# A change to a kernel

A Trainium2 kernel in raw Bass. Each change is traced through the code before it is run; then its result is given, and at the end why.

## The inputs

From the reference program:

~~~python
D_MODEL = 1024
BATCH = 1
SEQ = 512
DEPTH = 1
DEC_BATCH = 8
DEC_SEQ = 1
PAST_LEN = 4096
PAGE_SIZE = 128
CHUNK = 128
A_HEADS = 8
A_HEAD_DIM = D_MODEL // A_HEADS
A_WIDTH = A_HEADS * A_HEAD_DIM
B_HEAD_DIM = 64
B_HEADS = D_MODEL // B_HEAD_DIM
B_WIDTH = B_HEADS * B_HEAD_DIM
W_LORA = 64
A_LORA = 64
G_LORA = 128
SHIFT_WIDTH = 3 * B_WIDTH + W_LORA + A_LORA + G_LORA
OFF_U = 0
OFF_V = A_WIDTH
OFF_SHIFT = 2 * A_WIDTH
OFF_GATE_A = OFF_SHIFT + SHIFT_WIDTH
OFF_GATE_B = OFF_GATE_A + D_MODEL
IN_COLS = OFF_GATE_B + D_MODEL
N_GROUPS = 4
EXPERTS_PER_GROUP = 8
N_EXPERTS = N_GROUPS * EXPERTS_PER_GROUP
TOP_K = 2
D_EXPERT = 256
RMS_EPS = 1e-6
LN_EPS = 1e-5
GN_EPS = 64e-5
kernel_name = 'hybrid_sgu_rwkv7_hmoe_step'
~~~

The reference program's inputs, by name, type and shape:

~~~text
x_prompt: float32 [1, 512, 1024]
x_sample: float32 [8, 1, 1024]
state_wkv: float32 [1, 8, 16, 64, 64]
state_shift: float32 [1, 8, 3328]
norm_mix_w: float32 [1, 1024]
w_in: float32 [1, 1024, 7424]
sgu_ln_w: float32 [1, 8, 128]
sgu_ln_b: float32 [1, 8, 128]
sgu_w_s: float32 [1, 8, 128, 128]
sgu_b: float32 [1, 8, 128]
rwkv_mu: float32 [1, 3328]
w_lora_up: float32 [1, 64, 1024]
w_bias: float32 [1, 1024]
a_lora_up: float32 [1, 64, 1024]
a_bias: float32 [1, 1024]
g_lora_up: float32 [1, 128, 1024]
k_k: float32 [1, 1024]
k_a: float32 [1, 1024]
r_k: float32 [1, 16, 64]
lnx_w: float32 [1, 16, 64]
lnx_b: float32 [1, 16, 64]
proj_a: float32 [1, 1024, 1024]
proj_b: float32 [1, 1024, 1024]
w_out: float32 [1, 1024, 1024]
norm_ffn_w: float32 [1, 1024]
router_group: float32 [1, 1024, 4]
router_group_bias: float32 [1, 4]
router_expert: float32 [1, 1024, 32]
router_expert_bias: float32 [1, 32]
moe_w_gate: float32 [1, 32, 1024, 256]
moe_w_up: float32 [1, 32, 1024, 256]
moe_w_down: float32 [1, 32, 256, 1024]
norm_final_w: float32 [1024]
~~~

## The kernel

This version passes the check below. Parts that the changes do not touch are left out, as marked.

~~~python
import math
from collections import namedtuple
from contextlib import ExitStack
import concourse.bass as bass
from concourse import mybir
F32 = mybir.dt.float32
I32 = mybir.dt.int32
ALU = mybir.AluOpType
ACT = mybir.ActivationFunctionType
AX = mybir.AxisListType
P = 128
D = 1024
NK = D // P
TP = 512
TS = 8
T = TP + TS
TH = T // 2
NT = TP // P
HD = 64
NP = D // P
CH = 64
NC = TP // CH
G = 2
GP = NP // G
# ... lines 25 to 48 left out
SETS = 3
# ... lines 50 to 54 left out
    def __init__(self, eng, sem, base=0):
        self.eng, self.sem, self.n, self.base = eng, sem, 0, base
# ... lines 57 to 70 left out
        step.did(eng.scalar_tensor_tensor(out=t, in0=t, scalar=-0.5, in1=x, op0=ALU.mult, op1=ALU.mult))
        step.wait()
        step.did(eng.scalar_tensor_tensor(out=y, in0=t, scalar=1.5, in1=y, op0=ALU.add, op1=ALU.mult))
# ... lines 74 to 79 left out
    start, rows = VEC[name]
# ... lines 81 to 83 left out
    def sem(name):
        sems.append(nc.alloc_semaphore(name))
        return sems[-1]
# ... lines 87 to 95 left out
        step.did(eng.affine_select(out=view, in_=view, compare_op=op, fill=fill, base=base,
                                   pattern=pattern, channel_multiplier=cm))
# ... lines 98 to 111 left out
        rows = m.causal[HD * half:HD * (half + 1), :]
# ... lines 113 to 132 left out
    step.did(eng.scalar_tensor_tensor(out=out, in0=diff[:, :], scalar=mu, in1=cols[:, 1:T + 1],
                                      op0=ALU.mult, op1=ALU.add))
    step.wait()
def first_rows(eng, m, pair, own, sem):
    other = slice(HD, P) if own.start == 0 else slice(0, HD)
    which = own.start // HD
    first = m.cum[own, pair, 0:CH]
    then = m.cum[own, pair, 1:CH + 1]
    eng.tensor_tensor(m.bk[own, pair, own], m.br[own, pair, 0:CH], m.pi[own, pair, :], ALU.mult).then_inc(sem, 1)
    eng.tensor_tensor(m.bk[own, pair, other], m.k[own, pair, 0:CH], m.pi[own, pair, :], ALU.mult).then_inc(sem, 1)
    eng.tensor_tensor(m.L[own, pair, which, 0:CH], m.kk[own, pair, 0:CH], first, ALU.mult).then_inc(sem, 1)
    eng.tensor_tensor(m.L[own, pair, which, CH:P], m.r[own, pair, 0:CH], then, ALU.mult).then_inc(sem, 1)
# ... lines 145 to 187 left out
def product(eng, bank, w, x, first=True, last=True):
# ... lines 189 to 208 left out
def phase_inputs(nc, m, a):
    ctx, sb, ps, sem = open_phase(nc)
    with ctx:
# ... lines 212 to 214 left out
        before = [sb(f"rk_before{e}", [P, T]) for e in range(2)]
        tw = sb("rk_tw", [P, T])
        ta = [sb(f"rk_ta{e}", [P, T]) for e in range(2)]
        carry = sb("rk_carry", [P, NC, CH + 1])
# ... lines 219 to 227 left out
        rows = m.k_flat[:, 0:P]
# ... lines 229 to 239 left out
        s_w = [sem(f"r_w{n}") for n in range(SETS)]
# ... lines 241 to 243 left out
        (s_step, s_prod, s_t1, s_xf, s_sum, s_wsum, s_before, s_mixed, s_zw, s_za, s_tw, s_decay, s_scan, s_rate,
         s_kx, s_kk2, s_rkk, s_ss, s_bo, s_ss_read, s_bo_read, s_za_read, s_bonus, s_ln, s_rn) = (sem("r_" + n) for n in names)
        lo, hi = slice(0, HD), slice(HD, P)
# ... lines 247 to 250 left out
        s_x = [sem(f"t_x{j}") for j in range(NT + 1)]
        s_vec, s_sq, s_ms, s_rstd, s_scaled, s_xt, s_xe, s_zero, s_table, s_vt, s_ve, s_shift, s_ident, s_const = \
            (sem("t_" + n) for n in ("vec", "sq", "ms", "rstd", "scaled", "xt", "xe", "zero", "table", "vt", "ve", "shift",
# ... lines 254 to 256 left out
        s_pi, s_ex, s_norm_used, s_first = (sem("f_" + n) for n in ("pi", "ex", "norm_used", "first"))
# ... lines 258 to 270 left out
        def _(eng):
# ... lines 272 to 281 left out
            eng.wait_ge(s_w[0], 16)
# ... lines 283 to 289 left out
            def rows_of_pair(p):
                eng.wait_ge(s_ex, p + 1)
                eng.wait_ge(s_norm_used, p + 1)
                if p < NP - 1:
                    first_rows(eng, m, p, lo, s_first)
                first_rows(eng, m, p, hi, s_first)
            for s in range(1, RKV_SETS):
                eng.wait_ge(s_w[s % SETS], 16 * (s // SETS) + 16)
# ... lines 298 to 309 left out
        def _(eng):
            for j in range(NT):
                eng.dma_start(x_tile[j], a["x_prompt"][0, j * P:(j + 1) * P, :]).then_inc(s_x[j], 16)
            eng.dma_start(x_tile[NT], a["x_sample"][:, 0, :]).then_inc(s_x[NT], 16)
# ... lines 314 to 319 left out
            def load(s):
                first = OFF_SHIFT + RKV[s % 3] * D + s // 3 * 2 * P
                eng.dma_start(w[:, s % SETS], w_cols(a["w_in"], slice(first, first + 2 * P))).then_inc(s_w[s % SETS], 16)
# ... lines 323 to 340 left out
        def _(eng):
            def turn_x(at, j):
# ... lines 343 to 347 left out
                for h in range(2):
                    if at >= 2:
                        eng.wait_ge(s_xe, 2 * (at - 2) + h + 1)
                    for k in range(4):
                        kk = 4 * h + k
                        last = eng.transpose(psx[2 * (at % 2) + h][:, k * n:(k + 1) * n], x_tile[j][:, kk * P:(kk + 1) * P],
# ... lines 354 to 383 left out
            def low_rank(p):
# ... lines 385 to 390 left out
                for half in range(2):
                    at = slice(half * TH, (half + 1) * TH)
                    zw = eng.matmul(psz[:, half, 0:TH], lw[lo, e, :], m.lora_in[lo, at], start=True, stop=True)
                    za = eng.matmul(pss[:, half, 0:TH], lw[hi, e, :], m.lora_in[hi, at], start=True, stop=True)
                zw.then_inc(s_zw, 1)
                za.then_inc(s_za, 1)
            def head_sums(p):
# ... lines 398 to 403 left out
                for half in range(2):
                    at = slice(half * TH, (half + 1) * TH)
                    for own, other in ((lo, hi), (hi, lo)):
# ... lines 407 to 410 left out
            for s in range(RKV_SETS):
                b, p, sums, ws_done = rkv_blocks(m, w, s), s // 3 * 2, 5 * s, 4 * s
                eng.wait_ge(s_w[s % SETS], 16 * (s // SETS) + 16)
# ... lines 414 to 447 left out
        def _(eng):
            eng.wait_ge(s_zero, 1)
# ... lines 450 to 454 left out
            for j in range(NT + 1):
                n = P if j < NT else TS
                eng.wait_ge(s_x[j], 16)
# ... lines 458 to 463 left out
            for j in range(2, NT):
                eng.activation(x_tile[j], x_tile[j], ACT.Copy, scale=rstd[:, j:j + 1]).then_inc(s_scaled_late, 1)
            def turned(s):
                eng.wait_ge(s_prod, 7 * s + 1)
                if s >= 2:
                    eng.wait_ge(s_mixed, 2 * (s - 2) + 2)
                eng.activation(cols[s % 2][0][:, late], bank_x[:, 0:TH], ACT.Copy).then_inc(s_t1, 1)
            for n in range(2):
                eng.wait_ge(s_lp, n + 1)
                eng.activation(split(xcols[:, n, 1:T + 1]), halves(psl[n]), ACT.Copy).then_inc(s_le, 1)
                if n:
                    turned(0)
                eng.wait_ge(s_xs, n + 1)
                if n == 0:
                    eng.activation(m.lora_in[0:HD, :], xs[0:HD, 0, :], ACT.Tanh).then_inc(s_lora, 1)
                    eng.activation(m.lora_in[HD:P, :], xs[HD:P, 0, :], ACT.Copy).then_inc(s_lora, 1)
# ... lines 480 to 492 left out
            def kept_sums(p):
                eng.wait_ge(s_bo, p + 1)
                eng.activation(split(ta[p % 2][:, :]), halves(psz), ACT.Copy).then_inc(s_bo_read, 1)
# ... lines 496 to 506 left out
            def squares(p):
                eng.wait_ge(s_kx, p + 1)
                eng.activation(at_pair(m.bonus, p), at_pair(m.kk, p), ACT.Square, scale=vec(m, "k_k")[:, p:p + 1])\
# ... lines 510 to 516 left out
            def exponentials(p):
                eng.wait_ge(s_scan, p + 1)
                eng.activation(m.pi[:, p, :], m.cum[:, p, 1:CH + 1], ACT.Exp, scale=-1.0).then_inc(s_pi, 1)
                eng.wait_ge(s_pi, p + 1)
                eng.activation(m.cum[:, p, 0:CH + 1], m.cum[:, p, 0:CH + 1], ACT.Exp).then_inc(s_ex, 1)
            def shifted(s, e):
# ... lines 523 to 529 left out
                eng.activation(m.shift_last[:, :, c], src[:, TP:T + 1], ACT.Copy)
                eng.activation(before[e][:, TP:T], prev[:, c, :], ACT.Copy)
                eng.activation(before[e][:, 1:TP], src[:, 1:TP], ACT.Copy, scale=mu).then_inc(s_before, 1)
            def first_block(s):
                eng.wait_ge(s_prod, 7 * s + 3)
                eng.activation(cols[s % 2][0][:, early], bank_x[:, 0:TH], ACT.Copy).then_inc(s_xf, 1)
            for i in range(NP // 2):
                p, s = 2 * i, 3 * i
                if i:
                    turned(s)
# ... lines 540 to 549 left out
                turned(s + 1)
# ... lines 551 to 555 left out
                turned(s + 2)
                first_block(s + 2)
                exponentials(p)
                exponentials(p + 1)
# ... lines 560 to 571 left out
        def _(eng):
# ... lines 573 to 585 left out
            eng.memset(ms[:, :], 1.0).then_inc(s_zero, 1)
# ... lines 587 to 638 left out
            step = Steps(eng, s_step)
# ... lines 640 to 669 left out
            def key_rows(p):
                s = p // 2 * 3
                mixed(s, p % 2, at_pair(m.kk, p))
                eng.wait_ge(s_mixed, 2 * s + p % 2 + 1)
                eng.sem_inc(s_kx, 1)
            def keys(p):
                eng.wait_ge(s_rate, p + 1)
                step.did(eng.tensor_tensor(at_pair(m.k, p), at_pair(m.k, p), at_pair(m.kk, p), ALU.mult))
                step.did(eng.scalar_tensor_tensor(out=at_pair(m.br, p), in0=ta[p % 2][:, :], scalar=1.0, in1=at_pair(m.kk, p),
# ... lines 679 to 686 left out
            def products(p):
                eng.wait_ge(s_mixed, 2 * (p // 2 * 3 + 1) + p % 2 + 1)
                step.wait()
                for own, other in ((lo, hi), (hi, lo)):
# ... lines 691 to 696 left out
            def scaled(p):
                eng.wait_ge(s_rn, p + 1)
                eng.scalar_tensor_tensor(out=at_pair(m.kk, p), in0=at_pair(m.kk, p), scalar=key[:, 0, p:p + 1],
# ... lines 700 to 760 left out
            eng.wait_ge(s_ex, NP)
            eng.wait_ge(s_norm_used, NP)
            first_rows(eng, m, NP - 1, lo, s_first)
            bonus(p + 1)
def load_uv(eng, m, a, slot, h):
    for n, off in enumerate((OFF_V, 0)):
        eng.dma_start(m.w_uv[:, slot, n], w_cols(a["w_in"], slice(h * P + off, h * P + off + P))).then_inc(m.s_uv[slot], 16)
def phase_chunks(nc, m, a):
    ctx, sb, ps, sem = open_phase(nc)
    with ctx:
        pi, L, bk = m.pi, m.L, m.bk
        bkt = sb("ck_bkt", [P, NP, P])
        wv = sb("ck_wv", [P, NP, 2, HD])
        mbs = [sb(f"ck_mb{n}", [P, NP, P]) for n in range(2)]
        XQ = sb("ck_XQ", [P, NP, 2, CH])
        Vs = [sb(f"ck_V{n}", [P, NP, CH]) for n in range(2)]
        V = Vs[0]
        rh = sb("ck_rh", [P, NP, HD])
        st = sb("ck_st", [P, NP, HD])
        sh = m.lora_in[0:3 * NSH, 0:3 * P].rearrange("r (n c) -> r n c", n=3)
# ... lines 781 to 794 stand in the diff
        NL = len(LEVELS)
        NX = NL + 1
        block = ctx.enter_context(nc.Block())
        def grp(g):
            return slice(g * GP, (g + 1) * GP)
        def b4(ap):
            return ap[:, 0:GP * P].rearrange("p (n c) -> p n c", c=P)
        def b64(ap, at=0):
            return ap[:, at:at + GP * HD].rearrange("p (n c) -> p n c", c=HD)
        lo, hi = slice(0, HD), slice(HD, P)
        HP = GP // 2
        def heads(g):
            for n in range(HP):
                for t in range(2):
                    for own, other in ((lo, hi), (hi, lo)):
                        yield t, n, g * GP + t * HP + n, own, other
        def rows_at(t, lv, own, other):
            return other if t and lv % 2 else own
        def out_r(g, t, n):
            return RB[g][:, t, n * CH:(n + 1) * CH]
        def out_xq(g, t, n):
            return XB[g][:, t, n * 2 * CH:(n + 1) * 2 * CH]
        def out_u(g, t, n):
            return XB[g][:, t, n * HD:(n + 1) * HD]
        def two(ap, width, part=slice(0, HD)):
            return ap[:, :, 0:HP * width].rearrange("p t (n c) -> p t n c", c=width)[:, :, :, part]
        def by_type(ap):
            return ap.rearrange("p (t n) c -> p t n c", t=2)
        def tokens(c):
# ... lines 824 to 835 stand in the diff
            eng.tensor_tensor(bk[rows, :, rows], m.br[rows, :, at], pi[rows, :, :], ALU.mult).then_inc(s_bk, 1)
            eng.tensor_tensor(bk[rows, :, others], m.k[rows, :, at], pi[rows, :, :], ALU.mult).then_inc(s_bk, 1)
        @block.tensor
        def _(eng):
# ... lines 840 to 846 stand in the diff
                    p = g * GP + n
                    for rows, which in ((lo, 0), (hi, 1)):
                        eng.matmul(n_out[rows, n, :], bk[rows, p, rows], L[rows, p, which, :], start=True, stop=True)
                    for rows, others, which in ((lo, hi, 0), (hi, lo, 1)):
                        last = eng.matmul(k_out[others, n, :], bk[rows, p, others], L[rows, p, which, :],
                                          start=True, stop=True)
                last.then_inc(s_eo[g], 1)
            def turn_bk(c, g):
                if c:
                    eng.wait_ge(s_sa[g], c)
                elif g == 1:
                    eng.wait_ge(s_sh_e, 1)
                for n in range(GP):
                    p = g * GP + n
                    last = eng.transpose(b4(XB[g][:, 0])[:, n, :], bk[:, p, :], m.ident[:, :])
                last.then_inc(s_tk[g], 1)
            def turn_v(c, g):
                if c:
                    eng.wait_ge(s_y_e[g], c)
                elif g == 1:
                    eng.wait_ge(s_sv_e, 1)
                for n in range(GP):
                    for own, other in ((lo, hi), (hi, lo)):
                        last = eng.matmul(b64(XB[g][:, 1])[other, n, :], m.v[own, g * GP + n, tokens(c)], m.ident[own, own],
                                          start=True, stop=True)
                last.then_inc(s_tb[g], 1)
            def first_products(c, g):
                eng.wait_ge(s_v1[g], c + 1)
                for t, n, p, own, other in heads(g):
                    last = eng.matmul(b64(RB[g][:, 0])[own, t * HP + n, :], XQ[own, p, 1, :], Vs[0][own, p, :], start=True, stop=True)
                last.then_inc(s_w[g], 1)
                eng.wait_ge(s_lk[g], 2 * c + 2)
                for t, n, p, own, other in heads(g):
                    last = eng.matmul(b64(RB[g][:, 1])[own, t * HP + n, :], Vs[0][own, p, :], XQ[own, p, 1, :], start=True, stop=True)
# ... lines 881 to 889 stand in the diff
                if lv < NL - 1:
                    for t, n, p, own, other in heads(g):
                        at, to = rows_at(t, lv, own, other), rows_at(t, lv + 1, own, other)
                        last = eng.matmul(out_r(g, t, n)[to], XQ[at, p, 1, :], V[at, p, :], start=True, stop=True)
                    last.then_inc(s_w[g], 1)
                if lv == 0:
                    eng.wait_ge(s_bkt[g], c + 1)
                    eng.wait_ge(s_v_e[g], c * 2 + 2)
                if lv in (3, 4):
                    eng.wait_ge(s_rh_e[g], 2 * c + lv - 2)
                for t, n, p, own, other in heads(g):
                    at, to = rows_at(t, lv, own, other), rows_at(t, lv + 1, own, other)
                    if lv < NL - 2:
                        last = eng.matmul(out_xq(g, t, n)[to], V[at, p, :], XQ[at, p, :, :], start=True, stop=True)
                    else:
                        last = eng.matmul(out_xq(g, t, n)[to, 0:CH], V[at, p, :], XQ[at, p, 0, :], start=True, stop=True)
                last.then_inc(s_x[g], 1)
            def old_rhs(c, g):
                eng.wait_ge(s_s0[g], c * 2 + 2)
                for t, n, p, own, other in heads(g):
                    which = 0 if own == lo else 1
                    last = eng.matmul(b64(XB[g][:, 0], GP * HD)[rows_at(t, 1, own, other), t * HP + n, :], L[:, p, which, 0:CH],
                                      wv[:, p, which, :], start=True, stop=True)
                last.then_inc(s_rhs[g], 1)
            def old_y(c, g):
                for n in range(GP):
                    p = g * GP + n
                    eng.matmul(b64(XB[g][:, 1], GP * HD)[lo, n, :], wv[:, p, 0, :], L[:, p, 0, CH:P], start=True, stop=True)
                    last = eng.matmul(b64(XB[g][:, 1], GP * HD)[hi, n, :], wv[:, p, 1, :], L[:, p, 1, CH:P], start=True, stop=True)
                last.then_inc(s_ry[g], 1)
            def corrected(c, g):
                eng.wait_ge(s_rh_e[g], 2 * c + 2)
                eng.wait_ge(s_x_e[g], c * NX + NX)
                for t, n, p, own, other in heads(g):
                    at = rows_at(t, 1, own, other)
                    last = eng.matmul(out_u(g, t, n)[own], XQ[at, p, 0, :], rh[at, p, :], start=True, stop=True)
                last.then_inc(s_u[g], 1)
            def new_state(c, g):
                eng.wait_ge(s_u_e[g], c * 2 + 2)
                for n in range(GP):
                    p = g * GP + n
                    eng.matmul(b64(XB[g][:, 0], GP * HD)[lo, n, :], bkt[:, p, 0:HD], wv[:, p, 0, :], start=True, stop=True)
                    last = eng.matmul(b64(XB[g][:, 0], GP * HD)[hi, n, :], bkt[:, p, HD:P], wv[:, p, 1, :], start=True, stop=True)
                last.then_inc(s_s[g], 1)
            def new_y(c, g):
                mb = mbs[c % 2]
                for n in range(GP):
                    p = g * GP + n
                    eng.matmul(b64(XB[g][:, 1], GP * HD)[lo, n, :], wv[lo, p, 0, :], mb[lo, p, CH:P], start=True, stop=True)
                    last = eng.matmul(b64(XB[g][:, 1], GP * HD)[hi, n, :], wv[hi, p, 1, :], mb[hi, p, CH:P], start=True, stop=True)
                last.then_inc(s_y[g], 1)
            for n in range(3):
                last = eng.transpose(XB[1][0:3 * NSH, 0, n * P:(n + 1) * P],
# ... lines 943 to 947 left out
            for n in range(6):
                for rows in (lo, hi):
                    last = eng.matmul(XB[1][rows, 1, n * HD:(n + 1) * HD],
                                      V[rows, n, :], m.ident[rows, rows], start=True, stop=True)
            last.then_inc(s_sv, 1)
            for c in range(NC):
                for g in range(G):
                    turn_bk(c, g)
                for g in range(G):
                    turn_v(c, g)
                for g in range(G):
                    first_products(c, g)
                for lv in range(NL):
                    for g in range(G):
                        level(c, lv, g)
                if c + 1 < NC:
                    scores(c + 1, 0)
                for g in range(G):
                    corrected(c, g)
                if c + 1 < NC:
                    scores(c + 1, 1)
                for g in range(G):
                    new_state(c, g)
                for g in range(G):
                    new_y(c, g)
            for g in range(G):
                eng.wait_ge(s_st[g], NC)
                for n in range(GP):
                    last = eng.transpose(b4(XB[g][:, 0])[0:HD, n, :], st[:, g * GP + n, :], m.ident[:, :])
                last.then_inc(s_fin, 1)
            x = row_blocks(m.xT, m.xS)
            eng.wait_ge(m.s_uv[0], 32)
            product(eng, m.psv[:, 0], first_v[:, 0:NK // 2, :], x.a11, last=False).then_inc(m.s_hp, 1)
            eng.wait_ge(s_t2, 2 * (NK // 2))
            product(eng, m.psv[:, 1], m.t2_first, x.s2, last=False).then_inc(m.s_hp, 1)
        @block.scalar
        def _(eng):
            def exponentials(c):
                if c > 1:
                    eng.wait_ge(s_bk, c * 4 - 4)
                eng.activation(pi[:, :, :], running(c, 1, CH + 1), ACT.Exp, scale=-1.0).then_inc(s_pi, 1)
                eng.wait_ge(s_pi, c)
                eng.activation(running(c, 0, CH + 1), running(c, 0, CH + 1), ACT.Exp).then_inc(s_px, 1)
            eng.activation(V[:, 1, :].rearrange("p (b n) -> p b n", b=TS), m.lw_sample[:, :, :].rearrange("p n b -> p b n"),
                           ACT.Exp).then_inc(s_lw, 1)
            for n, t in ((0, m.r), (2, m.k), (3, m.v), (4, m.kk), (5, m.br)):
                eng.activation(V[:, n, :].rearrange("p (b n) -> p b n", b=TS), t[:, :, TP:T].rearrange("p n b -> p b n"),
                               ACT.Copy).then_inc(s_lw, 1)
            eng.wait_ge(s_sh, 1)
            eng.activation(sh[:, :, :], XB[1][0:3 * NSH, 0, 0:3 * P].rearrange("r (n c) -> r n c", n=3), ACT.Copy)\
               .then_inc(s_sh_e, 1)
            eng.wait_ge(s_sv, 1)
# ... lines 1000 to 1005 stand in the diff
                    eng.activation(bkt[:, grp(g), :], b4(XB[g][:, 0]), ACT.Copy).then_inc(s_bkt[g], 1)
                for g in range(G):
                    eng.wait_ge(s_tb[g], c + 1)
                    eng.activation(wv[hi, grp(g), 0, :], b64(XB[g][:, 1])[hi], ACT.Copy).then_inc(s_v_e[g], 1)
                    eng.activation(wv[lo, grp(g), 1, :], b64(XB[g][:, 1])[lo], ACT.Copy).then_inc(s_v_e[g], 1)
                    eng.wait_ge(s_x[g], c * NX + 1)
                    eng.activation(XQ[:, grp(g), 1, :], b64(RB[g][:, 1]), ACT.Copy).then_inc(s_x_e[g], 1)
                for g in range(G):
                    if c:
                        eng.wait_ge(s_st[g], c)
                        eng.activation(wv[lo, grp(g), 0, :], st[lo, grp(g), :], ACT.Copy).then_inc(s_s0[g], 1)
                for lv in range(NL):
                    for g in range(G):
                        eng.wait_ge(s_x[g], c * NX + lv + 2)
                        if lv < NL - 2:
                            eng.activation(by_type(XQ[:, grp(g), :, :].rearrange("p n k c -> p n (k c)")),
                                           two(XB[g], 2 * CH, slice(0, 2 * CH)), ACT.Copy).then_inc(s_x_e[g], 1)
# ... lines 1023 to 1036 stand in the diff
        @block.vector
        def _(eng):
            step = Steps(eng, s_step)
            def masked_n(c, g):
                eng.wait_ge(s_eo[g], c + 1)
                eng.tensor_tensor(mbs[c % 2][:, grp(g), :], b4(RB[g][:, 0]),
                                  m.causal[:, :].unsqueeze(1).to_broadcast([P, GP, P]), ALU.mult).then_inc(s_mb[g], 1)
            def masked_k(c, g, rows, which):
                mask = m.causal[:, :].unsqueeze(1).to_broadcast([P, GP, P])
                eng.wait_ge(s_eo[g], c + 1)
                eng.tensor_tensor(L[rows, grp(g), which, :], b4(RB[g][:, 1])[rows], mask[rows], ALU.mult).then_inc(s_lk[g], 1)
            def turned(c, g):
                eng.wait_ge(s_x1[g], c + 1)
                eng.transpose(Vs[0][:, grp(g), :], XQ[:, grp(g), 0, :]).then_inc(s_v1[g], 1)
            def masked_r(c, lv, g):
                V = Vs[(lv + 1) % 2]
                eng.wait_ge(s_w[g], c * NL + lv + 1)
                if lv == 0:
                    eng.tensor_tensor(V[:, grp(g), :], b64(RB[g][:, 0]),
                                      m.levels[:, 1, :].unsqueeze(1).to_broadcast([P, GP, CH]), ALU.mult).then_inc(s_w_e[g], 1)
                else:
                    eng.tensor_tensor(by_type(V[:, grp(g), :]), two(RB[g], CH),
                                      m.levels[:, lv + 1, :].unsqueeze(1).unsqueeze(1).to_broadcast([P, 2, HP, CH]),
                                      ALU.mult).then_inc(s_w_e[g], 1)
            def corrected(c, g):
                eng.wait_ge(s_u[g], c + 1)
                eng.tensor_copy(by_type(wv[hi, grp(g), 1, :]), two(XB[g], HD)[hi]).then_inc(s_u_e[g], 1)
            def new_state(c, g):
                eng.wait_ge(s_s[g], c + 1)
# ... lines 1066 to 1076 stand in the diff
                masked_k(0, g, hi, 0)
                masked_k(0, g, lo, 1)
            eng.wait_ge(s_zero, 2)
            eng.wait_ge(s_sv, 1)
            for g in range(G):
                turned(0, g)
            for c in range(NC):
                for lv in range(NL):
# ... lines 1085 to 1114 stand in the diff
            def with_diagonal(c, g):
                eng.wait_ge(s_mb[g], c + 1)
                if c:
                    eng.wait_ge(s_u[g], c)
                eng.tensor_tensor(XQ[:, grp(g), 1, :], mbs[c % 2][:, grp(g), 0:CH],
                                  m.ident2[:, :].unsqueeze(1).to_broadcast([P, GP, CH]), ALU.add).then_inc(s_nb[g], 1)
                eng.wait_ge(s_nb[g], c + 1)
                eng.tensor_tensor(XQ[:, grp(g), 0, :], XQ[:, grp(g), 1, :],
                                  m.levels[:, 0, :].unsqueeze(1).to_broadcast([P, GP, CH]), ALU.mult).then_inc(s_x1[g], 1)
            def decayed(c, g):
# ... lines 1125 to 1130 stand in the diff
            for g in range(G):
                eng.sem_inc(s_s0[g], 2)
            for g in range(G):
# ... lines 1134 to 1150 stand in the diff
                    decayed(c, g)
                for g in range(G):
                    eng.wait_ge(s_st[g], c + 1)
# ... lines 1154 to 1161 stand in the diff
            for k in range(NK // 2):
                eng.tensor_tensor(first_u[:, k, :], first_u[:, k, :], first_v[:, k, :], ALU.subtract).then_inc(s_t2, 1)
            eng.wait_ge(s_t2, NK // 2)
            for k in range(NK // 2):
                eng.tensor_tensor(m.t2_first[:, k, :], first_u[:, NK // 2 + k, :], first_u[:, k, :], ALU.subtract).then_inc(s_t2, 1)
        @block.sync
        def _(eng):
            for h in range(2):
                load_uv(eng, m, a, h, h)
            eng.wait_ge(s_sh_e, 1)
            eng.dma_start(a["new_shift_prompt"][0, 0].rearrange("(c p) -> c p", p=P), sh[0:NSH, 0, :]).then_inc(s_out, 16)
            eng.dma_start(a["new_shift_sample"][0, 0:2].rearrange("t (c p) -> (t c) p", p=P), sh[NSH:3 * NSH, 0, :]).then_inc(s_out, 16)
            for n in range(1, 3):
                eng.dma_start(a["new_shift_sample"][0, 3 * n - 1:3 * n + 2].rearrange("t (c p) -> (t c) p", p=P), sh[:, n, :])\
                   .then_inc(s_out, 16)
            eng.wait_ge(s_sto, G)
            eng.dma_start(a["new_wkv_prompt"][0, 0].rearrange("(n e) i j -> i n e j", e=2),
                          sto[:, :, :].rearrange("i n (e j) -> i n e j", e=2)).then_inc(m.s_wkv, 16)
            eng.wait_ge(s_out, 64)
def phase_gating(nc, m, a):
    ctx, sb, ps, sem = open_phase(nc)
    with ctx:
# ... lines 1184 to 1206 left out
        (s_row, s_bias, s_xf, s_gv, s_gu, s_t, s_t1, s_sum, s_mv, s_ln, s_rs, s_vn, s_sp, s_ya, s_step, s_zero, s_eps, s_cv,
         s_ws, s_piece, s_pool) = \
            (sem("u_" + n) for n in ("row", "bias", "xf", "gv", "gu", "t", "t1", "sum", "mv", "ln", "rs", "vn", "sp", "ya", "step",
                                     "zero", "eps", "cv", "ws", "piece", "pool"))
# ... lines 1211 to 1244 left out
        def _(eng):
# ... lines 1246 to 1253 left out
            def spatial(h):
                eng.wait_ge(s_vn, h + 1)
                if h:
                    eng.wait_ge(s_ya, h)
# ... lines 1258 to 1315 left out
        def _(eng):
# ... lines 1317 to 1322 left out
            for h in range(NP + 1):
# ... lines 1324 to 1327 left out
                eng.activation(tile_a(h)[:, late], bank_x[:, 0:TH], ACT.Copy).then_inc(s_t1, 1)
# ... lines 1329 to 1337 left out
        def _(eng):
            step = Steps(eng, s_step)
# ... lines 1340 to 1362 left out
            def turned(c):
                return pst[:, c * P:(c + 1) * P] if c < NT else psx[0:TS, 0:P]
            def rows(c):
                return P if c < NT else TS
            def moments(h):
                eng.wait_ge(s_t, h + 1)
                for c in range(NT + 1):
                    step.did(eng.bn_stats(st[0:rows(c), c, :], turned(c)))
# ... lines 1371 to 1376 left out
            def centred(h):
                if h == 0:
                    eng.wait_ge(s_row, 32)
                for c in range(NT + 1):
                    step.did(eng.scalar_tensor_tensor(out=turned(c), in0=turned(c), scalar=mv[0:rows(c), c, 0:1],
                                                      in1=lnw[0:rows(c), h * P:(h + 1) * P], op0=ALU.subtract, op1=ALU.mult))
            def normed(h):
                eng.wait_ge(s_rs, h + 1)
                step.wait()
                for c in (NT, *range(NT)):
                    out = vn[:, c, :] if c < NT else vns[:, h * P:(h + 1) * P]
                    ins = eng.scalar_tensor_tensor(out=out, in0=turned(c), scalar=rstd[0:rows(c), c:c + 1],
                                                   in1=lnb[0:rows(c), h * P:(h + 1) * P], op0=ALU.mult, op1=ALU.add)
                ins.then_inc(s_vn, 1)
            def gated(h):
# ... lines 1392 to 1401 left out
                eng.tensor_tensor(m.ya[:, h, 0:TP], pss[:, :], gu[:, h % 2, 0:TP], ALU.mult)
                eng.tensor_tensor(m.ya[:, h, TP:T], psw[:, 0:TS], gu[:, h % 2, TP:T], ALU.mult).then_inc(s_ya, 1)
# ... lines 1404 to 1422 left out
            eng.memset(mv[:, :, :], 1.0).then_inc(s_zero, 1)
            eng.wait_ge(s_zero, 1)
# ... lines 1425 to 1458 left out
def phase_merge(nc, m, a):
    ctx, sb, ps, sem = open_phase(nc)
    with ctx:
# ... lines 1462 to 1474 left out
        turned, means, squares = psq[:, 0:HD], psq[:, HD:2 * HD], psq[:, 2 * HD:3 * HD]
        by_pair = lambda ap: ap.rearrange("p (n b) -> p n b", b=TS)
        (s_t1, s_sum, s_xg, s_xp, s_g, s_mul, s_mg, s_ws, s_m, s_yc, s_sq, s_v, s_var, s_l, s_og, s_ogs, s_ln, s_rs,
         s_yb, s_step, s_rows) = \
# ... lines 1479 to 1483 left out
        lo, hi = slice(0, HD), slice(HD, P)
# ... lines 1485 to 1488 left out
        a_rows = row_blocks(m.ya, as_sums(m.w_lo))
# ... lines 1490 to 1493 left out
        def rows_of(i):
            kind, q = GATES_AHEAD[i]
            return gate_rows if kind == "gate" else a_rows if q < NP // 2 else b_rows
# ... lines 1497 to 1526 left out
        def _(eng):
# ... lines 1528 to 1545 left out
            def sample_turned():
                for rows in (lo, hi):
                    last = eng.matmul(turned[rows, :], m.ys[rows, :], m.ident[rows, rows], start=True, stop=True)
# ... lines 1549 to 1614 left out
        def _(eng):
# ... lines 1616 to 1626 left out
            for i in range(1, n_sets):
# ... lines 1628 to 1635 left out
                eng.activation(dst[:, 0, late], bank_x[:, 0:TH], ACT.Copy).then_inc(s_t1, 1)
# ... lines 1637 to 1643 left out
                if p < NP:
# ... lines 1645 to 1647 left out
                    eng.activation(split(og[:, p % 3, :]), halves(psl), ACT.Copy).then_inc(s_og, 1)
                    eng.wait_ge(s_og, p + 1)
                    eng.activation(ogs[:, p, :], og[:, p % 3, TP:T], ACT.Copy).then_inc(s_ogs, 1)
# ... lines 1651 to 1663 left out
        def _(eng):
            step = Steps(eng, s_step)
# ... lines 1666 to 1694 left out
            def sample_rows():
                eng.wait_ge(s_yst, 1)
                eng.tensor_copy(y_sample.rearrange("p n b -> p b n"), turned.rearrange("p (b n) -> p b n", b=TS))\
# ... lines 1698 to 1772 left out
            for i in range(1, n_sets):
# ... lines 1774 to 1787 left out
                if p == 0:
                    first_sum(a_rows)
# ... lines 1790 to 1799 left out
                if p == 0:
                    second_sum(a_rows, 0)
# ... lines 1802 to 1815 left out
                if p == 0:
                    third_sum(a_rows, 0)
# ... lines 1818 to 1820 left out
                if p == 0:
                    fourth_sum(a_rows, 0)
# ... lines 1823 to 1839 left out
def load_gate_up(eng, m, a, x, expert, halved=False):
    for half, sem in enumerate(m.s_gate_up[x][:1 + halved]):
        rows = slice(half * NK // 2, (half + 1) * NK // 2) if halved else slice(0, NK)
# ... lines 1843 to 1852 left out
def phase_tail(nc, m, a):
    ctx, sb, ps, sem = open_phase(nc)
    NTT = NT + 1
    NL = NG + NE
    with ctx:
# ... lines 1858 to 1944 left out
        s_x = [sem(f"o_in{j}") for j in range(NTT)]
        s_tok = [sem(f"o_tok{j}") for j in range(NTT)]
        s_keep = [sem(f"o_keep{j}") for j in range(NTT)]
        (s_w, s_o, s_os, s_lo, s_x2, s_sq, s_ms, s_xn, s_t1, s_t2, s_ts, s_te, s_te2, s_tes, s_r, s_lg, s_rts, s_zero,
         s_step) = (sem("o_" + n) for n in ("w", "o", "os", "lo", "x2", "sq", "ms", "xn", "t1", "t2", "ts", "te", "te2",
                                            "tes", "r", "lg", "rts", "zero", "step"))
# ... lines 1951 to 1954 left out
        s_y = [sem(f"e_y{n}") for n in range(2)]
# ... lines 1956 to 1960 left out
        s_fx, s_gf, s_diag, s_fp, s_fs, s_fsq, s_dev, s_gain, s_root, s_fo, s_rows, s_out = \
# ... lines 1962 to 1964 left out
        at = {j: i for i, j in enumerate(order)}
# ... lines 1966 to 1976 left out
        def _(eng):
            for j in range(NT):
                eng.dma_start(x2w[:, j, :], a["x_prompt"][0, j * P:(j + 1) * P, :]).then_inc(s_x[j], 16)
            eng.dma_start(x2s[0:TS, :], a["x_sample"][:, 0, :]).then_inc(s_x[NT], 16)
# ... lines 1981 to 2023 left out
            eng.wait_ge(s_y[0], n * 16 + NE // 2 * 16)
            eng.wait_ge(s_y[1], NE // 2 * 16)
# ... lines 2026 to 2029 left out
            for j, s_from, count in ((NT, s_rows, 1), (0, s_fo, 1), (1, s_fo, 2), (3, s_rows, 2), (2, s_fo, 3)):
                eng.wait_ge(s_from, count)
                if j < NT:
                    eng.dma_start(a["y_prompt"][0, j * P:(j + 1) * P, :], gained[j]).then_inc(s_out, 16)
                else:
                    eng.dma_start(a["y_sample"][:, 0, :], gained[j]).then_inc(s_out, 16)
            eng.wait_ge(s_out, 16 * NTT)
        @code.gpsimd
        def _(eng):
# ... lines 2039 to 2056 left out
            def scatter(x, rows):
                eng.indirect_dma_start(out=m.d_y2, out_offset=bass.IndirectOffsetOnAxis(ap=rows, axis=0),
                                       in_=yo[:, x, :], in_offset=None, bounds_check=4 * PITCH - 1, oob_is_err=False)\
                   .then_inc(s_y[x], 16)
# ... lines 2061 to 2094 left out
        def _(eng):
# ... lines 2096 to 2221 left out
            def turn(at):
                for kk in range(NK):
                    last = eng.transpose(psT[:, kk // 4, (kk % 4) * P:(kk % 4 + 1) * P], xg[:, at, kk * P:(kk + 1) * P],
                                         m.ident[:, :])
                last.then_inc(s_t, 1)
            def gate_up(x, at, slots_of, out, loaded, second_half):
                w = m.wgu[x].rearrange("p n k (h f) -> p k n h f", h=2)
                for kk in range(NK):
                    if kk == 0:
                        eng.wait_ge(m.s_gate_up[x][0], loaded)
                    if kk == NK // 2 and second_half is not None:
                        eng.wait_ge(m.s_gate_up[x][1], second_half)
                    for h, rows in enumerate(halves_of):
                        last = eng.matmul(psg[out][rows, 0:DE].rearrange("s (n f) -> s n f", n=2),
                                          xgT[:, at, kk, slots_of], w[:, kk, :, h, :], start=(kk == 0), stop=(kk == NK - 1))
# ... lines 2237 to 2239 left out
            def down(x, out):
                for kk in range(DE // P):
                    for h, rows in enumerate(halves_of):
                        last = eng.matmul(psd[out][rows, :], hT[:, out, kk, :], m.wd[x][:, kk, h * 512:(h + 1) * 512],
                                          start=(kk == 0), stop=(kk == DE // P - 1))
# ... lines 2245 to 2329 left out
        def _(eng):
# ... lines 2331 to 2341 left out
            def evacuate(j, half, s_from, s_to):
# ... lines 2343 to 2345 left out
                eng.activation(xnT[:, j % 2, 4 * half:4 * half + 4, :], psT[:, half, :].rearrange("p (k t) -> p k t", t=P),
                               ACT.Copy).then_inc(s_to, 1)
            eng.wait_ge(s_zero, 1)
# ... lines 2349 to 2367 left out
            def rows(at):
                eng.activation(xgT[:, at, 0:4, :], psT[:, 0, :].rearrange("p (k s) -> p k s", s=P), ACT.Copy).then_inc(s_xgT, 1)
# ... lines 2370 to 2372 left out
            eng.activation(yo[:, 0, :], psA[:, 0, :], ACT.Copy).then_inc(s_first, 1)
            eng.wait_ge(s_first_t, 1)
            to = xgT[:, 0, :, 0:CAP].rearrange("p (h q) s -> p q h s", h=2)
            for b in range(2):
                eng.activation(to[:, 2 * b:2 * b + 2], psT[:, b, 0:2 * P].rearrange("p (q h s) -> p q h s", q=2, h=2),
                               ACT.Copy).then_inc(s_xgT, 1)
# ... lines 2379 to 2385 left out
            def hidden(out):
                eng.activation(hT[:, out, :, :], psh[:, 0:P].rearrange("p (k s) -> p k s", s=CAP), ACT.Copy).then_inc(s_hte, 1)
# ... lines 2388 to 2427 left out
            def scale_final(i, nth):
                eng.wait_ge(s_gain, nth)
                eng.wait_ge(s_root, i + 1)
                eng.activation(gained[final[i]], gained[final[i]], ACT.Copy, scale=rstd[0:size[final[i]], i:i + 1]).then_inc(s_rows, 1)
# ... lines 2432 to 2441 left out
        def _(eng):
            step = Steps(eng, s_step)
# ... lines 2444 to 2448 left out
            eng.memset(ms[:, :], 1.0).then_inc(s_zero, 1)
            def add(j):
                eng.wait_ge(s_x[j], 16)
# ... lines 2452 to 2536 left out
            def turned(at):
                eng.tensor_copy(xgT[:, at, 4:8, :], psT[:, 1, :].rearrange("p (k s) -> p k s", s=P)).then_inc(s_xgT, 1)
# ... lines 2539 to 2594 left out
            def result_block(k):
                eng.wait_ge(s_down, k + 1)
                if k >= 2:
                    eng.wait_ge(s_y[k % 2], 16 * (k // 2))
# ... lines 2599 to 2661 left out
            for k in range(NE):
# ... lines 2663 to 2667 left out
                if turned_at(k):
                    eng.wait_ge(s_t, turned_at(k) + 1)
                    turned(turned_at(k) % 2)
# ... lines 2671 to 2683 left out
            with eng.Fori(0, n) as q:
# ... lines 2685 to 2690 left out
                eng.wait_ge(s_y[0], q * 16 + NE // 2 * 16)
# ... lines 2692 to 2695 left out
                turned(0)
# ... lines 2697 to 2748 left out
def build(nc, a):
# ... lines 2750 to 2759 left out
    with whole:
# ... lines 2761 to 2781 left out
        spare = sb("spare", [P, NP * NC * (CH + 1)])
        m.w_hi = spare[:, 0:NK // 2 * D]
        mixer, sb = scope()
        with mixer:
# ... lines 2786 to 2799 left out
            with rwkv:
                m.k_flat, m.kk_flat, m.br_flat, m.v_flat = (sb(n + "_all", [P, NP * T]) for n in ("k", "kk", "br", "v"))
                m.k, m.kk, m.br, m.v = (t.rearrange("p (n t) -> p n t", t=T)
                                        for t in (m.k_flat, m.kk_flat, m.br_flat, m.v_flat))
                m.cum = spare.rearrange("p (n c) -> p n c", n=NP)
                m.pi = sb("ck_pi", [P, NP, CH])
                m.L = sb("ck_L", [P, NP, 2, P])
                m.bk = sb("ck_bk", [P, NP, P])
# ... lines 2808 to 2814 left out
            m.ya = mixer.enter_context(nc.sbuf_tensor("ya", [P, NP, T], F32))
# ... lines 2816 to 2859 left out
~~~

## The check

Each version is built for the chip and then run in the instruction-level simulator with its race detector on. The run must end, and the outputs must be finite and agree with the reference within bounds. A version can fail by a data race, a semaphore race, a deadlock, NaN or inf, wrong values, a read of memory that it has not written, or a refusal by the build. The simulator fills memory that was never written with NaN and refuses most reads of bytes that still belong to an earlier tile.

## Change 1, to the kernel above

~~~diff
--- before.py
+++ after.py
@@ -781,14 +781,14 @@
         sto = m.kk_flat[0:HD, 0:NP * P].rearrange("i (n c) -> i n c", c=P)
         RB = [m.psv, ps("ck_r1", [P, 2, 512])]
         XB = [ps(f"ck_x{g}", [P, 2, 512]) for g in range(G)]
-        s_step, s_zero, s_px, s_pi, s_ar, s_bk, s_fin, s_sto, s_out = \
-            (sem("k_" + n) for n in ("step", "zero", "px", "pi", "ar", "bk", "fin", "sto", "out"))
+        s_step, s_zero, s_px, s_pi, s_bk, s_fin, s_sto, s_out = \
+            (sem("k_" + n) for n in ("step", "zero", "px", "pi", "bk", "fin", "sto", "out"))
         s_lw, s_sv, s_sh, s_sv_e, s_sh_e, s_t2 = (sem("k_" + n) for n in ("lw", "sv", "sh", "sv_e", "sh_e", "t2"))
         first_v, first_u = m.w_uv[:, 0, 0], m.w_uv[:, 0, 1]
         def pair_sems(name):
             return [sem(f"k_{name}{g}") for g in range(G)]
-        s_eo, s_tk, s_tb, s_w, s_x, s_rhs, s_ry, s_u, s_y, s_s = \
-            (pair_sems(n) for n in ("eo", "tk", "tb", "w", "x", "rhs", "ry", "u", "y", "s"))
+        s_ar, s_eo, s_tk, s_tb, s_w, s_x, s_rhs, s_ry, s_u, s_y, s_s, s_ya = \
+            (pair_sems(n) for n in ("ar", "eo", "tk", "tb", "w", "x", "rhs", "ry", "u", "y", "s", "ya"))
         s_mb, s_lk, s_nb, s_bkt, s_v_e, s_x1, s_v1, s_w_e, s_x_e, s_rh_e, s_u_e, s_y_e, s_sa, s_st, s_s0 = \
             (pair_sems(n) for n in ("mb", "lk", "nb", "bkt", "v_e", "x1", "v1", "w_e", "x_e", "rh_e", "u_e", "y_e",
                                     "sa", "st", "s0"))
@@ -824,12 +824,16 @@
             return slice(c * CH, (c + 1) * CH)
         def running(c, first, last):
             return m.cum[:, :, c * (CH + 1) + first:c * (CH + 1) + last]
-        def a_rows(eng, c, rows, which):
-            eng.tensor_tensor(L[rows, :, which, 0:CH], m.kk[rows, :, tokens(c)], running(c, 0, CH)[rows], ALU.mult)\
-               .then_inc(s_ar, 1)
-        def r_rows(eng, c, rows, which):
-            eng.tensor_tensor(L[rows, :, which, CH:P], m.r[rows, :, tokens(c)], running(c, 1, CH + 1)[rows], ALU.mult)\
-               .then_inc(s_ar, 1)
+        def a_rows(eng, c, g, rows, which):
+            eng.wait_ge(s_px, c)
+            eng.wait_ge(s_rhs[g], c)
+            eng.tensor_tensor(L[rows, grp(g), which, 0:CH], m.kk[rows, grp(g), tokens(c)], running(c, 0, CH)[rows, grp(g)],
+                              ALU.mult).then_inc(s_ar[g], 1)
+        def r_rows(eng, c, g, rows, which):
+            eng.wait_ge(s_px, c)
+            eng.wait_ge(s_ry[g], c)
+            eng.tensor_tensor(L[rows, grp(g), which, CH:P], m.r[rows, grp(g), tokens(c)], running(c, 1, CH + 1)[rows, grp(g)],
+                              ALU.mult).then_inc(s_ar[g], 1)
         def b_k_rows(eng, c, rows):
             at = tokens(c)
             others = hi if rows == lo else lo
@@ -840,7 +844,7 @@
             def scores(c, g):
                 n_out, k_out = b4(RB[g][:, 0]), b4(RB[g][:, 1])
                 if c:
-                    eng.wait_ge(s_ar, c * 4)
+                    eng.wait_ge(s_ar[g], c * 4)
                     eng.wait_ge(s_bk, c * 4)
                     eng.wait_ge(s_w_e[g], c * NL)
                 for n in range(GP):
@@ -881,9 +885,9 @@
                 last.then_inc(s_x[g], 1)
             def level(c, lv, g):
                 eng.wait_ge(s_x_e[g], c * NX + lv + 1)
+                if lv == 1:
+                    old_rhs(c, g)
                 if lv == 2:
-                    old_rhs(c, g)
-                if lv == 3:
                     old_y(c, g)
                 eng.wait_ge(s_w_e[g], c * NL + lv + 1)
                 V = Vs[(lv + 1) % 2]
@@ -1000,6 +1004,7 @@
             eng.activation(m.sv[:, :, :], XB[1][:, 1, 0:6 * HD].rearrange("p (n j) -> p n j", n=6), ACT.Copy)\
                .then_inc(s_sv_e, 1)
             eng.wait_ge(s_zero, 2)
+            exponentials(1)
             for c in range(NC):
                 for g in range(G):
                     eng.wait_ge(s_tk[g], c + 1)
@@ -1023,14 +1028,19 @@
                         else:
                             eng.activation(by_type(XQ[:, grp(g), 0, :]), two(XB[g], 2 * CH), ACT.Copy).then_inc(s_x_e[g], 1)
                         if lv == 2:
+                            if c:
+                                eng.wait_ge(s_ya[g], c)
                             eng.activation(rh[:, grp(g), :], b64(XB[g][:, 0], GP * HD), ACT.Copy).then_inc(s_rh_e[g], 1)
                         if lv == 3:
                             eng.activation(m.r[:, grp(g), tokens(c)], b64(XB[g][:, 1], GP * HD), ACT.Copy).then_inc(s_rh_e[g], 1)
-                    if lv == 0 and c + 1 < NC:
-                        exponentials(c + 1)
                 for g in range(G):
                     eng.wait_ge(s_u[g], c + 1)
                     eng.activation(by_type(wv[lo, grp(g), 0, :]), two(XB[g], HD)[lo], ACT.Copy).then_inc(s_u_e[g], 1)
+                if c + 2 < NC:
+                    exponentials(c + 2)
+                for g in range(G):
+                    eng.wait_ge(s_y[g], c + 1)
+                    eng.activation(rh[:, grp(g), :], b64(XB[g][:, 1], GP * HD), ACT.Copy).then_inc(s_y_e[g], 1)
             for g in range(G):
                 eng.wait_ge(s_fin, g + 1)
                 eng.activation(sto[:, grp(g), :], b4(XB[g][:, 0])[0:HD], ACT.Copy).then_inc(s_sto, 1)
@@ -1066,11 +1076,6 @@
                 if c:
                     eng.wait_ge(s_s0[g], c * 2 + 2)
                 eng.tensor_tensor(st[:, grp(g), :], b64(XB[g][:, 0], GP * HD), st[:, grp(g), :], ALU.add).then_inc(s_sa[g], 1)
-            def new_y(c, g):
-                y = m.r[:, grp(g), tokens(c)]
-                eng.wait_ge(s_y[g], c + 1)
-                eng.wait_ge(s_rh_e[g], c * 2 + 2)
-                eng.tensor_tensor(y, b64(XB[g][:, 1], GP * HD), y, ALU.add).then_inc(s_y_e[g], 1)
             for g in range(G):
                 masked_n(0, g)
             for g in range(G):
@@ -1085,30 +1090,26 @@
                     for g in range(G):
                         masked_r(c, lv, g)
                     if lv == 2 and c + 1 < NC:
-                        eng.wait_ge(s_px, c + 1)
-                        eng.wait_ge(s_rhs[0], c + 1)
-                        eng.wait_ge(s_rhs[1], c + 1)
-                        a_rows(eng, c + 1, lo, 0)
+                        a_rows(eng, c + 1, 0, lo, 0)
+                        a_rows(eng, c + 1, 1, lo, 0)
                     if lv == 3 and c + 1 < NC:
-                        eng.wait_ge(s_ry[0], c + 1)
-                        eng.wait_ge(s_ry[1], c + 1)
-                        r_rows(eng, c + 1, lo, 0)
+                        r_rows(eng, c + 1, 0, lo, 0)
+                        r_rows(eng, c + 1, 1, lo, 0)
                 if c + 1 < NC:
                     masked_n(c + 1, 0)
-                    masked_k(c + 1, 0, hi, 0)
                 for g in range(G):
                     corrected(c, g)
                 if c + 1 < NC:
-                    masked_k(c + 1, 0, lo, 1)
+                    masked_k(c + 1, 0, hi, 0)
+                new_state(c, 0)
+                if c + 1 < NC:
                     masked_n(c + 1, 1)
-                for g in range(G):
-                    new_state(c, g)
-                for g in range(G):
-                    new_y(c, g)
+                new_state(c, 1)
                 if c + 1 < NC:
                     turned(c + 1, 0)
+                    masked_k(c + 1, 0, lo, 1)
+                    turned(c + 1, 1)
                     masked_k(c + 1, 1, hi, 0)
-                    turned(c + 1, 1)
                     masked_k(c + 1, 1, lo, 1)
         @block.gpsimd
         def _(eng):
@@ -1125,6 +1126,10 @@
                 eng.wait_ge(s_sa[g], c + 1)
                 eng.tensor_tensor(st[:, grp(g), :], st[:, grp(g), :],
                                   running(c, CH, CH + 1)[:, grp(g), :].to_broadcast([P, GP, HD]), ALU.mult).then_inc(s_st[g], 1)
+            def summed_y(c, g):
+                y = m.r[:, grp(g), tokens(c)]
+                eng.wait_ge(s_y_e[g], c + 1)
+                eng.tensor_tensor(y, rh[:, grp(g), :], y, ALU.add).then_inc(s_ya[g], 1)
             eng.memset(st[:, :, :], 0.0).then_inc(s_zero, 1)
             eng.memset(wv[:, :, :, :], 0.0).then_inc(s_zero, 1)
             eng.wait_ge(s_zero, 2)
@@ -1134,17 +1139,19 @@
                 with_diagonal(0, g)
             for c in range(NC - 1):
                 eng.wait_ge(s_pi, c + 1)
-                eng.wait_ge(s_tk[0], c + 1)
-                eng.wait_ge(s_tk[1], c + 1)
+                for g in range(G):
+                    eng.wait_ge(s_tk[g], c + 1)
+                    eng.wait_ge(s_x1[g], c + 1)
+                    if c:
+                        eng.wait_ge(s_ya[g], c)
                 for rows in (lo, hi):
                     b_k_rows(eng, c + 1, rows)
-                eng.wait_ge(s_px, c + 1)
-                eng.wait_ge(s_rhs[0], c + 1)
-                eng.wait_ge(s_rhs[1], c + 1)
-                a_rows(eng, c + 1, hi, 1)
-                eng.wait_ge(s_ry[0], c + 1)
-                eng.wait_ge(s_ry[1], c + 1)
-                r_rows(eng, c + 1, hi, 1)
+                for g in range(G):
+                    a_rows(eng, c + 1, g, hi, 1)
+                for g in range(G):
+                    r_rows(eng, c + 1, g, hi, 1)
+                for g in range(G):
+                    eng.wait_ge(s_ar[g], 4 * c + 4)
                 for g in range(G):
                     with_diagonal(c + 1, g)
                 for g in range(G):
@@ -1154,8 +1161,14 @@
                 for g in range(G):
                     eng.wait_ge(s_y[g], c + 1)
                     eng.tensor_copy(wv[hi, grp(g), 1, :], st[hi, grp(g), :]).then_inc(s_s0[g], 1)
+                for g in range(G):
+                    eng.wait_ge(s_s0[g], 2 * c + 4)
+                for g in range(G):
+                    summed_y(c, g)
             for g in range(G):
                 decayed(NC - 1, g)
+            for g in range(G):
+                summed_y(NC - 1, g)
             for g in range(G):
                 eng.wait_ge(s_s0[g], 2 * NC)
             eng.wait_ge(m.s_uv[0], 32)
~~~

### Trace

1. The diff in order.
- Semaphores: `s_ar` becomes one per group and `s_ya` per group is new, a net gain of three.
- `a_rows`, `r_rows`: split by group, with waits on `s_px`, `s_rhs[g]`, `s_ry[g]` inside. They write `L[rows, grp(g), which, ...]`.
- `scores`: waits `s_ar[g]` at 4c.
- `level`: `old_rhs` (XB[g] bank 0, columns 256:512) moves to lv 1, and `old_y` (bank 1, columns 256:512) moves to lv 2.
- Scalar: `exponentials(1)` comes before the loop and `exponentials(c + 2)` after the u copies. `rh` at lv 2 waits `s_ya[g]`, and a new copy takes y from PSUM into `rh`.
- Vector: `new_y` is removed. The `masked_k`, `masked_n` and `new_state` order changes.
- Pool: `summed_y` is added, with extra waits on `s_x1`, `s_ya`, `s_ar` and `s_s0`.

2. `s_ar[g]` count. For chunk c+1 the vector engine gives one from `a_rows(..., lo, 0)` and one from `r_rows`, and Pool gives the same two. That is 4 per group per chunk. `scores(1, g)` needs 4, `scores(4, g)` 16, `scores(7, g)` 28. Can an increment of chunk c+2 meet a wait for c+1? `a_rows(c+2)` first waits `s_rhs[g] >= c+2`, given by `old_rhs(c+1)`, which tensor issues after `scores(c+1, g)` passed its own wait. Pool's wait at 4c+4 needs both engines' full share, so no such mixing exists.

3. WAR on `L`. `a_rows(c+1)` overwrites columns 0:CH, last read by `old_rhs(c)` and `scores(c)`. `s_rhs[g] >= c+1` covers both, since matmuls complete in program order. `r_rows` overwrites CH:P after `old_y(c)` through `s_ry[g] >= c+1`. `masked_k(c+1)` writes the other partition half after `s_eo[g] >= c+2`, later still on tensor. Operand shapes are [64, 4, 64] on all three sides.

4. Does `old_rhs` at lv 1 land on live PSUM? XB[g] bank 0 columns 256:512 held the `turn_bk` transposes. Level 0 waits `s_bkt[g] >= c+1` before its own XB matmuls, so that copy is complete. Its operand `wv` is ready by `s_s0[g] >= 2c+2` and the lv 0 wait on `s_v_e`; `L` is ready by `s_lk[g] >= 2c+2` in `first_products`. Level matmuls use columns 0:256 only (n is 0 or 1, width 128), so the result survives until the lv 2 copy. `start=True` on neighbours clears bits, not data, as the Trainium skill's PSUM page says, and every product is a single matmul.

5. Could tensor write a bank that scalar is reading? `old_rhs` at lv 1 follows `s_x_e[g] >= c*NX+2`, after the lv 0 XQ copy; scalar's next XB[g] read waits for level 1. `old_y` at lv 2 follows `s_x_e[g] >= c*NX+3` likewise. The `rh` copy reads bank 0 after the lv 2 product; level 3 waits `s_rh_e >= 2c+1` before writing XB. The `m.r` copy of bank 1 is covered at level 4 by `s_rh_e >= 2c+2`. Level 3 no longer writes bank 1 before its wait, which leaves less overlap than before.

6. `exponentials`. The first one writes `pi` before the loop; chunk 0's `bk` and `L` come from the earlier phase's `first_rows`, and no chunk 0 access in this phase reads `pi`. `exponentials(2)`, at the end of c=0, waits `s_bk >= 4`, which is `b_k_rows(1)` complete. `exponentials(7)` at c=5 waits 24, given in Pool's c=5 trip. `s_pi` and `s_px` rise one per call, so `s_px >= c+1` for chunk c+1 is met from the end of trip c-1. The in-place exp touches only its own 65 columns. `decayed(c)` reads columns exponentiated earlier, and Pool has already waited `s_px >= c` for them.

7. The new use of `rh`. Scalar waits `s_y[g] >= c+1`, so `corrected(c, g)`, earlier on tensor, has finished reading `rh`. Pool's `summed_y(c, g)` waits `s_y_e[g] >= c+1`. Is the lv 3 write to `m.r` visible to it, given that only the later copy is signalled? That write gives `s_rh_e = 2c+2`; tensor waits it in `corrected`, then gives `s_y`, which scalar waits before the copy behind `s_y_e`. The chain is complete. The next overwrite of `rh`, at lv 2 of c+1, waits `s_ya[g] >= c+1`. Each group writes its own slice.

8. PSUM around the y copy. It reads XB[g] bank 1. `turn_v(c+1, g)` waits `s_y_e[g] >= c+1`, while `turn_bk(c+1, g)` and the vector's `new_state` use bank 0. `new_y(c, 1)` writes XB[1] during the XB[0] copy, another bank. Pool touches only SBUF: `rh` and `m.r`.

9. Deadlock by Pool's wait on `s_s0[g] >= 2c+4` before `summed_y(c)`? Pool gives its one first; scalar gives the other in trip c+1 before the lv loop, needing `s_st[g] >= c+1` from `decayed(c)`, already issued. Its earlier needs in that trip (`s_tk`, `s_tb`, first products) rest on `s_sa`, `s_y_e`, `s_v1`, `s_lk`, none behind `summed_y`. Scalar then stands at lv 2 of c+1 for `s_ya[g] >= c+1`, now reachable. At c=6 the value is 16 = 2*NC, given in trip 7. The last `summed_y(7)` needs `s_y_e = 8`, from scalar before its `s_fin` wait.

10. Vector's new order. `masked_n(c+1, 1)` stands behind `new_state(c, 0)`, which needs tensor past `scores(c+1, 1)` and `s_u_e[0] >= 2c+2`. Those need `s_ar[1]`, `s_bk`, `s_w_e[1]`, both `corrected` calls and scalar's copy, all before this point. Pool's `with_diagonal(c+1, 1)` waits for that masking, then `turned(c+1, 1)` follows; there is no cycle. After `turned(c+1, 0)`, tensor may write RB[0] bank 0 while `masked_k(c+1, 0, lo, 1)` reads bank 1. Bank 1 is written only after `s_lk[0] >= 2c+4`. The same order holds for group 1.

11. `b_k_rows(c+1)` now waits, per group, `s_tk >= c+1`, `s_x1 >= c+1` and `s_ya >= c`. The last comes from the previous Pool trip, the second from `with_diagonal(c)`; neither is ahead of its source. `with_diagonal(c+1)` overwrites XQ after `s_u[g] >= c+1`, which follows the last XQ read. The removed `new_y` took only its own waits with it, and `s_y_e` still rises one per chunk per group.

12. The end of the phase. The last `summed_y` is not waited on by name before the block ends. The passing vector `new_y` ended likewise, and `open_phase` and the block's end are not printed, so the hand-over to later phases rests on unseen lines. Whether three more semaphores fit rests on the unseen lifetime of phase semaphores; 68 belong to this phase's printed lists.

13. No fault was found. The riskiest new access is the second use of `rh` with Pool's read of `m.r`. It is closed by `eng.wait_ge(s_ya[g], c)` on one side and by the `s_rh_e`, `s_y`, `s_y_e` chain on the other. The forecast is a pass, with the unprinted phase end as the remaining doubt.

Verdict before the run: it passes the check (chance of passing: 87 in 100).

### Result

The version passed the check. It also gave the right result on a Trainium2 chip.

## Why change 1 passed

A near version failed with a data race:

~~~text
RaceCondition: Serialization hazard (Pool instruction with Q7 core 4 reading SBUF partitions 64-79 then Pool instruction with Q7 core 0 reading SBUF partitions 64-79): the earlier instruction is Pool instruction #167 and engine Pool is only synchronized with Pool instructions through #166 when the current instruction issues; two Q7 cores both reading, or both writing, the same 16 SBUF partitions at the same time can corrupt data and hang the Pool engine (seen on trn2 hardware). Make the Pool engine wait for the earlier instruction's completion before it issues the current one.
Earlier instruction:
[cut]
~~~

From that version to this one:

~~~diff
--- before.py
+++ after.py
@@ -1140,6 +1140,9 @@
             for c in range(NC - 1):
                 eng.wait_ge(s_pi, c + 1)
-                eng.wait_ge(s_tk[0], c + 1)
-                eng.wait_ge(s_tk[1], c + 1)
+                for g in range(G):
+                    eng.wait_ge(s_tk[g], c + 1)
+                    eng.wait_ge(s_x1[g], c + 1)
+                    if c:
+                        eng.wait_ge(s_ya[g], c)
                 for rows in (lo, hi):
                     b_k_rows(eng, c + 1, rows)
@@ -1148,4 +1151,6 @@
                 for g in range(G):
                     r_rows(eng, c + 1, g, hi, 1)
+                for g in range(G):
+                    eng.wait_ge(s_ar[g], 4 * c + 4)
                 for g in range(G):
                     with_diagonal(c + 1, g)
~~~

It could most easily have broken on the Pool queue. Start-0 operands put core 4 on 64-79; `hi` operands put core 0 there.

The old kernel got that wait indirectly. `exponentials(c + 1)` ran after both groups' level 0, which needed `turned` and so `s_x1[g]`; thus `s_pi` covered the full-width `with_diagonal`. This change hoists `exponentials(1)` before the loop and runs the later ones a chunk ahead, so `s_pi` no longer covers it. `eng.wait_ge(s_x1[g], c + 1)` does, before the `hi` call of `b_k_rows`. The near version lacked it. Its message, core 4 then core 0 and synchronized through the instruction just before, likely names the last `with_diagonal(0, 1)` operation, since that function waits `s_nb[g]` just before it.

`eng.wait_ge(s_ya[g], c)` guards the new full-width `summed_y` before the next trip's `hi` rows. In the other direction, `s_mb[0]` reached Pool through a shared `s_ar` in the old kernel. Once split, it says nothing about group 1's `r_rows`; `eng.wait_ge(s_ar[g], 4 * c + 4)` restores the order. Failures from dropping only one of these waits are not run.

The trace in hindsight. The forecast was right. Steps 6 to 11 closed data order, semaphore counts and deadlock, but not the hazard that decides the near version. Step 11 treats the `s_x1` and `s_ya` waits only as possible deadlocks, "neither is ahead of its source", and step 2 treats the `s_ar` wait only as a count. None asks which Q7 cores share partitions 64-79, and step 6 does not note that moving `exponentials` removes what `s_pi` implied. Step 13 names the `rh` reuse as the riskiest access. Step 12 rests on left-out lines: the pass settles its doubts about semaphore room and the phase end for this version.

To carry over. When a change moves or splits a signal that Pool waits on, recheck each Pool pair, adjacent or not, whose operands, both read or both written, put different Q7 cores on the same partitions, as starts at 0 and 64 do here: there must still be a wait by Pool, directly or through a chain, for the earlier one's completion, or an explicit drain.
